# A change to a kernel

A Trainium2 kernel in Tile. Each change is traced through the code before it is run; then its result is given, and at the end why.

## The inputs

From the reference program:

~~~python
D_MODEL = 1024
BATCH = 1
SEQ = 1024
DEPTH = 1
PLE_DIM = 256
N_DIFF_HEADS = 8
DIFF_HEAD_DIM = 64
DIFF_V_DIM = 2 * DIFF_HEAD_DIM
N_RET_HEADS = 4
RET_KEY_DIM = 128
RET_VAL_DIM = 2 * RET_KEY_DIM
D_FF = 4 * D_MODEL
Q_BLOCK = 128
RET_CHUNK = 128
EPS = 1e-6
DIFF_QK_W = N_DIFF_HEADS * 2 * DIFF_HEAD_DIM
DIFF_V_W = N_DIFF_HEADS * DIFF_V_DIM
RET_QK_W = N_RET_HEADS * RET_KEY_DIM
RET_V_W = N_RET_HEADS * RET_VAL_DIM
IN_SPLITS = (DIFF_QK_W, DIFF_QK_W, DIFF_V_W,
             RET_QK_W, RET_QK_W, RET_V_W, RET_V_W,
             D_MODEL, D_MODEL)
D_IN = sum(IN_SPLITS)
kernel_name = "hybrid_diffattn_retention_gated_block"
_drawn_inputs = setup_inputs
def setup_inputs(seed: int = 0) -> dict:
    key = jax.random.key(seed)
    ks = jax.random.split(key, 24)
    f32 = jnp.float32
    nrm = lambda k, shape, s: (jax.random.normal(k, shape, f32) * s)
    gain = lambda k, shape: 1.0 + 0.02 * jax.random.normal(k, shape, f32)
    L = DEPTH
    return {
        "x": nrm(ks[0], (BATCH, SEQ, D_MODEL), 1.0),
        "p": nrm(ks[1], (DEPTH, BATCH, SEQ, PLE_DIM), 1.0),
        "g_mix": gain(ks[2], (L, D_MODEL)),
        "w_in": nrm(ks[3], (L, D_MODEL, D_IN), D_MODEL ** -0.5),
        "lam_q1": nrm(ks[4], (L, DIFF_HEAD_DIM), 0.1),
        "lam_k1": nrm(ks[5], (L, DIFF_HEAD_DIM), 0.1),
        "lam_q2": nrm(ks[6], (L, DIFF_HEAD_DIM), 0.1),
        "lam_k2": nrm(ks[7], (L, DIFF_HEAD_DIM), 0.1),
        "g_diff_sub": gain(ks[8], (L, DIFF_V_DIM)),
        "g_ret_sub": gain(ks[9], (L, N_RET_HEADS, RET_VAL_DIM)),
        "w_branch_diff": nrm(ks[10], (L, DIFF_V_W, D_MODEL), DIFF_V_W ** -0.5),
        "w_branch_ret": nrm(ks[11], (L, RET_V_W, D_MODEL), RET_V_W ** -0.5),
        "w_out": nrm(ks[12], (L, D_MODEL, D_MODEL), D_MODEL ** -0.5),
        "g_mlp": gain(ks[13], (L, D_MODEL)),
        "w_ff1": nrm(ks[14], (L, D_MODEL, D_FF), D_MODEL ** -0.5),
        "w_ff2": nrm(ks[15], (L, D_FF, D_MODEL), D_FF ** -0.5),
        "g_ple": gain(ks[16], (L, D_MODEL)),
        "w_ple_gate": nrm(ks[17], (L, D_MODEL, D_MODEL), D_MODEL ** -0.5),
        "w_ple": nrm(ks[18], (L, PLE_DIM, D_MODEL), PLE_DIM ** -0.5),
        "g_final": gain(ks[19], (D_MODEL,)),
    }
def setup_inputs(seed=0):
    import zlib
    import numpy as np
    out = dict(_drawn_inputs(seed))
    spreads = {}
    factors = {'g_mix': 2.93,
     'lam_k1': 4.391,
     'lam_q2': 4.605,
     'g_diff_sub': 178.721,
     'g_ret_sub': 75.953,
     'g_mlp': 10.022,
     'g_ple': 200.0,
     'g_final': 22.994,
     'p': 8.0,
     'w_ple_gate': 8.0,
     'w_ple': 8.0}
    for name, (base, spread) in spreads.items():
        noise = np.random.default_rng([zlib.crc32(name.encode()), seed]).standard_normal(out[name].shape)
        drawn = base * np.exp(spread * noise) if base else spread * noise
        out[name] = __import__('jax').numpy.asarray(drawn.astype(out[name].dtype))
    for name, factor in factors.items():
        out[name] = (out[name] * factor).astype(out[name].dtype)
    return out
~~~

## The kernel

This version passes the check below. Parts that the changes do not touch are left out, as marked.

~~~python
import math
from contextlib import ExitStack
import numpy as np
import concourse.bass as bass
import concourse.tile as tile
from concourse import mybir
from concourse._compat import with_exitstack
F32 = mybir.dt.float32
F32R = mybir.dt.float32r
AF = mybir.ActivationFunctionType
ALU = mybir.AluOpType
AX = mybir.AxisListType
PSUM = bass.MemoryType.PSUM
DRAM = bass.MemoryType.DRAM
P = 128
S = 1024
D = 1024
KT = D // P
ST = S // P
HALF = 512
HA = 8
HR = 4
DV = 256
DFF = 4096
DPLE = 256
EPS = 1e-6
LAM_INIT = 0.8 - 0.6 * math.exp(0.0)
C_QA, C_KA, C_VA, C_QR, C_KR, C_VR, C_GR, C_GA, C_GG = (
# ... lines 29 to 34 stand in the diff
    ret = np.zeros((P, HR, 3, P), np.float64)
    for h in range(HR):
        g = GAMMA[h]
        ret[:, h, 0, :] = (g ** (pos + 1.0))[None, :]
# ... lines 39 to 45 stand in the diff
        "alibi": np.ascontiguousarray(alibi.astype(np.float32)),
    }
@with_exitstack
def block_kernel(ctx: ExitStack, tc: tile.TileContext, t):
    nc = tc.nc
    count = [0]
    def uid(s):
        count[0] += 1
        return f"{s}_{count[0]}"
    big = ctx.enter_context(tc.tile_pool(name="big", bufs=1))
    small = ctx.enter_context(tc.tile_pool(name="small", bufs=1))
    pp = ctx.enter_context(tc.tile_pool(name="pp", bufs=2, space=PSUM))
    dram = ctx.enter_context(tc.tile_pool(name="dram", bufs=1, space=DRAM))
    def slot(tag, dt=F32, shape=(P, 2048), bufs=1):
        return big.tile(list(shape), dt, name=uid(tag), tag=tag, bufs=bufs)
    BANKS = {"mm": 2, "qk": 3, "sm": 2, "po": 1}
    def bank(tag="mm"):
        return pp.tile([P, HALF], F32, name=uid(tag), tag=tag, bufs=BANKS[tag])
    yr_d = dram.tile([P, KT, S], F32, name="yr_d")
    ya_d = dram.tile([P, KT, S], F32, name="ya_d")
    gt_d = dram.tile([P, 16, S], F32, name="gt_d")
    ident = small.tile([P, P], F32, name="ident")
    eps = small.tile([P, 1], F32, name="eps")
    mhalf = small.tile([P, 8], F32, name="mhalf")
    ones = small.tile([P, P], F32R, name="ones")
    gmlp = small.tile([P, KT], F32, name="gmlp")
    gple = small.tile([P, KT], F32, name="gple")
    gret = small.tile([P, KT], F32, name="gret")
    gdif = small.tile([P, 1], F32, name="gdif")
    lam2 = small.tile([P, 4], F32, name="lam2")
    neglam = small.tile([P, 1], F32, name="neglam")
    def stat(n=1):
        return small.tile([P, 8], F32, name=uid("stat"), tag="stat", bufs=16)[:, 0:n]
    def split(src, hi, lo, scale=None):
        if scale is None:
            nc.scalar.copy(out=hi, in_=src)
            nc.vector.tensor_tensor(out=lo, in0=src, in1=hi.bitcast(F32), op=ALU.subtract)
        else:
# ... lines 84 to 120 stand in the diff
        it = iter(tags)
        for half in range(2):
            row = []
            for quad in range(2):
                hi = slot(next(it), F32R).rearrange("p (k s) -> p k s", k=4)
                lo = slot(next(it), F32R).rearrange("p (k s) -> p k s", k=4)
                row.append((hi, lo))
            out.append(row)
        return out
    def act_at(act, half, kt):
        hi, lo = act[half][kt // 4]
        return hi[:, kt % 4, :], lo[:, kt % 4, :]
    def t_steps(act, half, wh, wl, evac):
        ps = bank()
        for kt in range(KT):
            ah, al = act_at(act, half, kt)
            nc.tensor.matmul(out=ps, lhsT=wh(kt), rhs=ah, start=(kt == 0), stop=False)
            nc.tensor.matmul(out=ps, lhsT=wh(kt), rhs=al, start=False, stop=False)
            nc.tensor.matmul(out=ps, lhsT=wl(kt), rhs=ah, start=False, stop=(kt == KT - 1))
            if kt == KT - 1:
                evac(ps)
            if kt % 2:
                yield
    def n_steps(act, st, wh, wl, ps):
        half, o = st // 4, (st % 4) * P
        for kt in range(KT):
            ah, al = act_at(act, half, kt)
            ah, al = ah[:, o:o + P], al[:, o:o + P]
            nc.tensor.matmul(out=ps, lhsT=ah, rhs=wh(kt), start=(kt == 0), stop=False)
            nc.tensor.matmul(out=ps, lhsT=ah, rhs=wl(kt), start=False, stop=False)
            nc.tensor.matmul(out=ps, lhsT=al, rhs=wh(kt), start=False, stop=(kt == KT - 1))
            if kt % 4 == 3:
                yield
    def run(steps):
        for _ in steps:
            pass
    queue = []
    def fill(n):
        while n > 0 and queue:
            try:
                next(queue[0])
                n -= 1
            except StopIteration:
                queue.pop(0)
    def drain():
        fill(1 << 30)
    def rstd_of(ss, n):
        w = ss.shape[1]
        ms = stat(w)
        nc.vector.tensor_scalar(out=ms, in0=ss, scalar1=1.0 / n, scalar2=EPS, op0=ALU.mult, op1=ALU.add)
        r = stat(w)
        nc.gpsimd.tensor_tensor(out=r, in0=ms, in1=mhalf[:, 0:w], op=ALU.pow)
        return r
    def norm_rows(x, xn):
        ss = stat()
        nc.scalar.activation(out=xn, in_=x, func=AF.Square, accum_out=ss)
        r = rstd_of(ss, D)
        nc.vector.tensor_scalar(out=xn, in0=x, scalar1=r, scalar2=None, op0=ALU.mult)
    def norm_turn(xn, gcol, act, half, kts):
        for kt in kts:
            ps = bank("sm")
# ... lines 182 to 184 left out
            hi, lo = act_at(act, half, kt)
            split(ps, hi, lo, scale=gcol[:, kt:kt + 1])
    def halves(tags):
        tiles = [slot(s).rearrange("p (a d) -> p a d", a=2) for s in tags]
        return lambda st: tiles[st // 2][:, st % 2, :]
    def hs(half):
        return slice(half * HALF, (half + 1) * HALF)
    x_d = t["x"][0]
    w_in = t["w_in"][0]
    T_TAGS = [f"T{i}" for i in range(8)]
    nc.sync.dma_start(out=ident, in_=t["ident"])
    nc.vector.memset(eps, EPS)
    nc.vector.memset(mhalf, -0.5)
    hT = act_tiles(T_TAGS)
    x0, xn0 = halves(("S0", "S1", "S2", "S3")), halves(("S7", "S8", "S9", "S10"))
    gbc = slot("Gb", F32, (P, D))
    def load_x0(st):
        nc.sync.dma_start(out=x0(st), in_=x_d[st * P:(st + 1) * P, :])
    def norm_st(st):
        xn = xn0(st)
        ss = stat()
        nc.scalar.activation(out=xn, in_=x0(st), func=AF.Square, accum_out=ss)
        r = rstd_of(ss, D)
        nc.vector.scalar_tensor_tensor(out=xn, in0=x0(st), scalar=r, in1=gbc, op0=ALU.mult, op1=ALU.mult)
        o = (st % 4) * P
        for quad in range(2):
            ps = bank("sm").rearrange("p (k s) -> p k s", s=P)
            for k in range(4):
                kt = quad * 4 + k
                nc.tensor.transpose(out=ps[:, k, :], in_=xn[:, kt * P:(kt + 1) * P], identity=ident)
            hi, lo = hT[st // 4][quad]
            split(ps, hi[:, :, o:o + P], lo[:, :, o:o + P])
    def load_constants():
        for dst, name in ((gmlp, "g_mlp"), (gple, "g_ple")):
            nc.sync.dma_start(out=dst, in_=t[name][0].rearrange("(k p) -> p k", p=P))
        nc.sync.dma_start(out=gret, in_=t["g_ret_sub"][0].rearrange("h (e p) -> p (h e)", p=P))
        nc.sync.dma_start(out=gdif, in_=t["g_diff_sub"][0].rearrange("(k p) -> p k", p=P))
        nc.vector.tensor_scalar(out=gdif, in0=gdif, scalar1=1.0 - LAM_INIT, scalar2=None, op0=ALU.mult)
        onesf = slot("S11")
        lamt = onesf[:, HALF:HALF + 256].rearrange("p (a d) -> p a d", a=4)
        nc.vector.memset(onesf[:, 0:P], 1.0 / P)
        nc.vector.tensor_copy(out=ones, in_=onesf[:, 0:P])
        for i, name in enumerate(("lam_q1", "lam_k1", "lam_q2", "lam_k2")):
            nc.sync.dma_start(out=lamt[:, i, :], in_=t[name].broadcast_to([P, 64]))
        for i in range(2):
            nc.vector.tensor_tensor(out=lamt[:, 2 * i, :], in0=lamt[:, 2 * i, :],
                                    in1=lamt[:, 2 * i + 1, :], op=ALU.mult)
            nc.vector.tensor_reduce(out=lam2[:, i:i + 1], in_=lamt[:, 2 * i, :], axis=AX.X, op=ALU.add)
        nc.scalar.activation(out=lam2[:, 2:4], in_=lam2[:, 0:2], func=AF.Exp)
        nc.vector.tensor_tensor(out=neglam, in0=lam2[:, 3:4], in1=lam2[:, 2:3], op=ALU.subtract)
        nc.vector.tensor_scalar(out=neglam, in0=neglam, scalar1=-LAM_INIT, scalar2=None, op0=ALU.add)
        rt = slot("S11").rearrange("p (h c n) -> p h c n", h=HR, n=P)[:, :, 0:3, :]
        nc.sync.dma_start(out=rt, in_=t["ret_tab"])
        return rt
    def cols_steps(act, w, c0, evac):
        wh, wl = load_cols(w, c0)
        for half in range(2):
            for u in range(2):
                yield from t_steps(act, half, lambda kt: wh[:, kt, u * P:(u + 1) * P],
                                   lambda kt: wl[:, kt, u * P:(u + 1) * P], lambda ps: evac(u, half, ps))
    def gate_steps(g):
        def evac(u, half, ps):
            o = slot("Ga", F32, (P, HALF), bufs=2)
            nc.scalar.copy(out=o, in_=ps)
            nc.sync.dma_start(out=gt_d[:, 2 * g + u, hs(half)], in_=o)
        return cols_steps(hT, w_in, C_GA + g * 256, evac)
    def qk_steps(cq, ck, evac):
# ... lines 252 to 261 stand in the diff
                if before:
                    before(st + a)
                steps = n_steps(hT, st + a, lambda kt: wh[:, kt, :], lambda kt: wl[:, kt, :], ps[:, a, :])
                next(steps)
                yield
                run(steps)
                if a == 1:
                    evac(st, ps)
                yield
    def bc4(a):
        return a[:, None, :].broadcast_to([P, 4, P])
    rtab = []
    def ret_qk(h):
        qd = slot("S0", F32R).rearrange("p (a s) -> p a s", a=2)
        kd = slot("S1", F32R).rearrange("p (a s) -> p a s", a=2)
        tmp = slot("S2").rearrange("p (a s) -> p a s", a=2)
        def evac(a, half, ps):
            f = tmp[:, a, hs(half)]
            nc.vector.tensor_tensor(
                out=f.rearrange("p (c n) -> p c n", n=P), in0=ps.rearrange("p (c n) -> p c n", n=P),
                in1=bc4(rtab[0][:, h, a, :]), op=ALU.mult)
            dst = kd if a else qd
            split(f, dst[:, 0, hs(half)], dst[:, 1, hs(half)])
        return (qd, kd, tmp), qk_steps(C_QR + h * P, C_KR + h * P, evac)
    def ret_kn(tmp):
        kn = slot("S3", F32R).rearrange("p (a c k) -> p a c k", a=2, k=P)
        for half in range(2):
            pt = bank("sm").rearrange("p (c k) -> p c k", k=P)
            for j in range(4):
                c = half * 4 + j
# ... lines 292 to 302 stand in the diff
            nc.scalar.activation(out=sg[:, st:st + 2, :], in_=ps, func=AF.Silu)
        return sg, v_steps(C_GR + h * DV, evac)
    PASSES = ((0, 0), (0, 1), (1, 0))
    def ret_scores(h, qd, kd):
        sT = slot("S7", F32R).rearrange("p (a c n) -> p a c n", a=2, n=P)
        s8 = slot("S8")
        st_f = s8[:, 0:S].rearrange("p (c n) -> p c n", n=P)
        for half in range(2):
            ps = bank("sm").rearrange("p (c n) -> p c n", n=P)
            four = slice(half * 4, half * 4 + 4)
            for j in range(4):
                cs = slice((half * 4 + j) * P, (half * 4 + j + 1) * P)
                for i, (x, y) in enumerate(PASSES):
                    nc.tensor.matmul(out=ps[:, j, :], lhsT=kd[:, x, cs], rhs=qd[:, y, cs],
                                     start=(i == 0), stop=(i == 2))
            nc.vector.tensor_tensor(out=st_f[:, four, :], in0=ps, in1=bc4(rtab[0][:, h, 2, :]), op=ALU.mult)
            split(st_f[:, four, :], sT[:, 0, four, :], sT[:, 1, four, :])
        return sT, s8[:, S:S + 2 * DV].rearrange("p (a e) -> p a e", a=2)
    def ret_chain(h, qd, kn, v, sg, sT, rfs):
        rsp = slot("Gb", F32R, (P, 1024)).rearrange("p (a b e) -> p a b e", a=2, b=2)
        ob = slot("S9").rearrange("p (c e) -> p c e", e=DV)
        gc = float(GAMMA[h] ** P)
        ss = stat(8)
        def update(c):
            up = bank("sm")[:, 0:DV]
            for i, (x, y) in enumerate(PASSES):
# ... lines 329 to 332 left out
            else:
                nc.vector.scalar_tensor_tensor(out=new, in0=rfs[:, (c - 1) % 2, :], scalar=gc, in1=up,
                                               op0=ALU.mult, op1=ALU.add)
            split(new, rsp[:, 0, c % 2, :], rsp[:, 1, c % 2, :])
        update(0)
        for c in range(ST):
            cs = slice(c * P, (c + 1) * P)
            if c % 2 == 0:
                ps = bank("qk").rearrange("p (a e) -> p a e", a=2)
# ... lines 342 to 344 left out
            for i, (l, r) in enumerate(mm):
                nc.tensor.matmul(out=ps[:, c % 2, :], lhsT=l, rhs=r, start=(i == 0), stop=(i == len(mm) - 1))
            if 0 < c + 1 < ST - 1:
                update(c + 1)
            nc.scalar.activation(out=ob[:, c, :], in_=ps[:, c % 2, :], func=AF.Square, accum_out=ss[:, c:c + 1])
            nc.vector.tensor_tensor(out=sg[:, c, :], in0=ps[:, c % 2, :], in1=sg[:, c, :], op=ALU.mult)
            fill(1)
        r = rstd_of(ss, DV)
        for c in range(ST):
            nc.vector.tensor_scalar(out=ob[:, c, :], in0=sg[:, c, :], scalar1=r[:, c:c + 1], scalar2=None, op0=ALU.mult)
        return ob
    def ret_turn(h, ob):
        yT = slot("S10").rearrange("p (e s) -> p e s", e=2)
        for e in range(2):
            for half in range(2):
                pt = bank("sm")
                for j in range(4):
                    nc.tensor.transpose(out=pt[:, j * P:(j + 1) * P],
                                        in_=ob[:, half * 4 + j, e * P:(e + 1) * P], identity=ident)
                nc.scalar.activation(out=yT[:, e, hs(half)], in_=pt, func=AF.Copy,
                                     scale=gret[:, h * 2 + e:h * 2 + e + 1])
# ... lines 366 to 374 stand in the diff
                src = ps[B64[c], :]
                if a == 0:
                    hi = qs[B64[c], c, sl]
                    nc.scalar.activation(out=hi, in_=src, func=AF.Copy, scale=0.125)
                    nc.vector.scalar_tensor_tensor(
                        out=qs[B64[1 - c], c, sl], in0=src, scalar=0.125, in1=hi.bitcast(F32),
                        op0=ALU.mult, op1=ALU.subtract)
                else:
                    for d in range(2):
                        nc.scalar.copy(out=kh[B64[d], c, sl], in_=src)
# ... lines 385 to 487 stand in the diff
                load_x0(i)
            norm_st(0)
        if st + 1 < ST:
            norm_st(st + 1)
        if st == ST - 2:
# ... lines 493 to 499 stand in the diff
    kn = ret_kn(qkd[2])
    for h in range(HR):
        if h:
            v, steps = ret_v(h)
            run(steps)
        sg, steps = ret_gr(h)
        for _ in range(4):
            next(steps)
        sT, rfs = ret_scores(h, qkd[0], qkd[1])
        run(steps)
        if h + 1 < HR:
# ... lines 511 to 518 stand in the diff
        drain()
# ... lines 520 to 545 stand in the diff
            nt = 2 * g + u
            sg = slot("Ga", F32, (P, HALF), bufs=2)
            nc.sync.dma_start(out=sg, in_=gt_d[:, gbase + nt, hs(half)])
            nc.scalar.activation(out=sg, in_=sg, func=AF.Sigmoid)
            finish(nt, half, ps, sg, mixr[g][:, u, hs(half)])
        return cols_steps(act, w, g * 256, evac)
# ... lines 552 to 558 stand in the diff
        yr.extend(act_tiles(T_TAGS))
# ... lines 560 to 572 stand in the diff
    def fin_a(nt, half, ps, sg, m):
        nc.vector.tensor_tensor(out=sg, in0=ps, in1=sg, op=ALU.mult)
        nc.vector.tensor_tensor(out=sg, in0=sg, in1=m, op=ALU.add)
# ... lines 576 to 586 stand in the diff
            ps = bank()
            run(n_steps(mixed, st, lambda kt: wq[kt // 4][0][:, kt % 4, :], lambda kt: wq[kt // 4][1][:, kt % 4, :], ps))
            xa = xs(st)[:, n0:n0 + HALF]
            nc.vector.tensor_tensor(out=xa, in0=ps, in1=xa, op=ALU.add)
            if n0:
                norm_rows(xs(st), xn(st))
                if st == 4:
                    h2T = act_tiles(T_TAGS)
                if st in (5, 6):
                    norm_turn(xn, gmlp, h2T, 0, range((st - 5) * 4, (st - 4) * 4))
    for c in range(DFF // 256):
        w1h, w1l = load_cols(t["w_ff1"][0], c * 256)
        w2h, w2l = load_pair(t["w_ff2"][0], c * 256)
        uh, ul = [slot(s, F32R).rearrange("p (k s) -> p k s", k=2) for s in SIDE[2 * (c % 2):2 * (c % 2) + 2]]
        for half in range(2):
            for f in range(2):
                def evac(ps):
                    r = slot("Ga", F32, (P, HALF), bufs=2)
                    nc.scalar.activation(out=r, in_=ps, func=AF.Relu)
                    nc.vector.scalar_tensor_tensor(out=r, in0=ps, scalar=0.0, in1=r, op0=ALU.max, op1=ALU.mult)
                    split(r, uh[:, f, hs(half)], ul[:, f, hs(half)])
                run(t_steps(h2T, half, lambda kt: w1h[:, kt, f * P:(f + 1) * P],
                            lambda kt: w1l[:, kt, f * P:(f + 1) * P], evac))
# ... lines 610 to 624 stand in the diff
            nc.sync.dma_start(out=gfin, in_=t["g_final"].unsqueeze(0).broadcast_to([P, D]))
        last = c == DFF // 256 - 1
        for st in range(ST):
            ss_ = slice(st * P, (st + 1) * P)
            for n0 in (0, HALF):
                ps = bank("qk")
                mm = [(a[:, k, ss_], w[:, k, n0:n0 + HALF]) for k in range(2)
                      for a, w in ((uh, w2h), (uh, w2l), (ul, w2h))]
                for i, (l, r) in enumerate(mm):
                    nc.tensor.matmul(out=ps, lhsT=l, rhs=r, start=(i == 0), stop=(i == len(mm) - 1))
                xa = xs(st)[:, n0:n0 + HALF]
                nc.vector.tensor_tensor(out=xa, in0=ps, in1=xa, op=ALU.add)
            if last:
                if st == 0:
                    xn = halves(SIDE)
                    h3T = act_tiles(T_TAGS)
                norm_rows(xs(st), xn(st))
                if st in (5, 6):
                    norm_turn(xn, gple, h3T, 0, range((st - 5) * 4, (st - 4) * 4))
    ss_a = stat(8)
    for n0 in (0, HALF):
        wq = [load_quad(t["w_ple_gate"][0], quad, n0, SIDE[2 * quad:2 * quad + 2] if n0 else None) for quad in range(2)]
        for st in range(ST):
            ss_ = slice(st * P, (st + 1) * P)
            pe = bank("qk")
            mm = [(a[:, k, ss_], w[:, k, n0:n0 + HALF]) for k in range(2)
                  for a, w in ((pT[0], wph), (pT[0], wpl), (pT[1], wph))]
            for i, (l, r) in enumerate(mm):
                nc.tensor.matmul(out=pe, lhsT=l, rhs=r, start=(i == 0), stop=(i == len(mm) - 1))
            ps = bank()
            run(n_steps(h3T, st, lambda kt: wq[kt // 4][0][:, kt % 4, :], lambda kt: wq[kt // 4][1][:, kt % 4, :], ps))
            if n0 == 0 and st < 2:
                norm_turn(xn, gple, h3T, 1, range(st * 4, st * 4 + 4))
            sg = slot("Ga", F32, (P, HALF), bufs=2)
            nc.scalar.activation(out=sg, in_=ps, func=AF.Sigmoid)
            nc.vector.tensor_tensor(out=sg, in0=pe, in1=sg, op=ALU.mult)
            xa = xs(st)[:, n0:n0 + HALF]
            nc.vector.tensor_tensor(out=xa, in0=sg, in1=xa, op=ALU.add)
# ... lines 663 to 671 stand in the diff
            r = rstd_of(ss, D)
            for m0 in (0, HALF):
                nc.vector.scalar_tensor_tensor(out=ob[:, m0:m0 + HALF], in0=xs(st)[:, m0:m0 + HALF], scalar=r,
                                               in1=gfin[:, m0:m0 + HALF], op0=ALU.mult, op1=ALU.mult)
                nc.sync.dma_start(out=t["out"][0, ss_, m0:m0 + HALF], in_=ob[:, m0:m0 + HALF])
_INS = ["x", "p", "g_mix", "w_in", "lam_q1", "lam_k1", "lam_q2", "lam_k2", "g_diff_sub", "g_ret_sub",
        "w_branch_diff", "w_branch_ret", "w_out", "g_mlp", "w_ff1", "w_ff2", "g_ple", "w_ple_gate",
        "w_ple", "g_final"]
def kernel(**inputs):
    import concourse.bacc as bacc
    from concourse.bass_utils import run_bass_kernel_spmd
    nc = bacc.Bacc("TRN2", target_bir_lowering=False, num_devices=1, dynamic_dma_scratch_size=2048)
    arrays, t = {}, {}
    given = {name: np.ascontiguousarray(inputs[name]) for name in _INS}
    given.update(shape_constants())
    for name, a in given.items():
        arrays[f"in_{name}"] = a
        t[name] = nc.dram_tensor(f"in_{name}", a.shape, mybir.dt.from_np(a.dtype), kind="ExternalInput").ap()
    t["out"] = nc.dram_tensor("out_0", (1, S, D), F32, kind="ExternalOutput").ap()
# ... lines 691 to 694 left out
~~~

## The check

Each version is built for the chip and then run in the instruction-level simulator with its race detector on. The run must end, and the outputs must be finite and agree with the reference within bounds. A version can fail by a data race, a semaphore race, a deadlock, NaN or inf, wrong values, a read of memory that it has not written, or a refusal by the build. The simulator fills memory that was never written with NaN and refuses most reads of bytes that still belong to an earlier tile. Tile gives a tile its slot at its first write; tiles of one tag take their slots in the order in which the code first writes them, while other ready work may be reordered; a deadlock over slots is found when the kernel is built.

## Change 1, to the kernel above

~~~diff
--- before.py
+++ after.py
@@ -29,6 +29,9 @@
     0, 1024, 2048, 3072, 3584, 4096, 5120, 6144, 7168)
 GAMMA = [1.0 - 2.0 ** (-5.0 - h) for h in range(HR)]
 MASKED = -1e30
+GATES = (1, 2, 1, 2, 1, 1, 0)
+PLAN = [(2, 3, 4, 5, 7, 8, 9, 10)] * 5 + [(2, 2, 3, 4, 4, 5, 5, 7), (3, 3, 4, 5, 5, 6, 6, 7), (3, 3, 4, 4, 4, 5, 5, 7)]
+LAST = 6
 def shape_constants():
     ident = np.eye(P, dtype=np.float32)
     pos = np.arange(P, dtype=np.float64)
@@ -39,7 +42,7 @@
         ret[:, h, 1, :] = (P ** -0.5 * g ** (P - 1.0 - pos))[None, :]
         ret[:, h, 2, :] = (pos[:, None] <= pos[None, :]) * g ** (-float(P))
     dist = 896.0 + pos[:, None] - np.arange(S, dtype=np.float64)[None, :]
-    alibi = np.stack([np.where(dist >= 0, -(2.0 ** -(h + 1.0)) * dist, MASKED) for h in range(HA)])
+    alibi = np.where(dist >= 0, -0.5 * dist, MASKED)
     return {
         "ident": ident,
         "ret_tab": np.ascontiguousarray(ret.astype(np.float32)),
@@ -84,37 +87,34 @@
             nc.scalar.activation(out=hi, in_=src, func=AF.Copy, scale=scale)
             nc.vector.scalar_tensor_tensor(
                 out=lo, in0=src, scalar=scale, in1=hi.bitcast(F32), op0=ALU.mult, op1=ALU.subtract)
-    def load_w(parts, tags=None, pieces=1):
-        raw = slot("raw", bufs=2)
-        for dst, src in parts:
-            nc.sync.dma_start(out=dst(raw), in_=src)
+    def load_w(sources, tags=None):
         hi = slot(tags[0], F32R) if tags else slot("wh", F32R, bufs=2)
         lo = slot(tags[1], F32R) if tags else slot("wl", F32R, bufs=2)
-        n = 2048 // pieces
-        for i in range(pieces):
-            c = slice(i * n, (i + 1) * n)
-            split(raw[:, c], hi[:, c], lo[:, c])
+        for i, src in enumerate(sources):
+            raw = raw_tile()
+            nc.sync.dma_start(out=raw.rearrange("p (a n) -> p a n", n=src.shape[-1]), in_=src)
+            c = slice(i * 1024, (i + 1) * 1024)
+            split(raw, hi[:, c], lo[:, c])
         return hi, lo
-    def w_cols(w, c0, n, k0=0, k1=KT):
+    def raw_tile():
+        return slot("raw", F32, (P, 1024), bufs=3)
+    def w_block(w, c0, n, k0, k1):
         return w[k0 * P:k1 * P, c0:c0 + n].rearrange("(kt p) n -> p kt n", p=P)
-    def load_cols(w, c0, pieces=1):
+    def load_cols(w, c0):
         f = lambda a: a.rearrange("p (kt n) -> p kt n", n=256)
-        n = KT // pieces
-        parts = [(lambda r, i=i: f(r)[:, i * n:(i + 1) * n, :], w_cols(w, c0, 256, i * n, (i + 1) * n))
-                 for i in range(pieces)]
-        hi, lo = load_w(parts, pieces=pieces)
+        hi, lo = load_w([w_block(w, c0, 256, 0, 4), w_block(w, c0, 256, 4, 8)])
         return f(hi), f(lo)
     def load_qk(cq, ck):
         f = lambda a: a.rearrange("p (a kt n) -> p a kt n", a=2, n=P)
-        hi, lo = load_w([(lambda r: f(r)[:, 0], w_cols(w_in, cq, P)), (lambda r: f(r)[:, 1], w_cols(w_in, ck, P))])
+        hi, lo = load_w([w_block(w_in, ck, P, 0, KT), w_block(w_in, cq, P, 0, KT)])
         return f(hi), f(lo)
     def load_quad(w, quad, n0, tags=None):
-        f = lambda r: r.rearrange("p (k n) -> p k n", k=4)
-        hi, lo = load_w([(f, w_cols(w, n0, HALF, quad * 4, quad * 4 + 4))], tags)
+        f = lambda a: a.rearrange("p (k n) -> p k n", k=4)
+        hi, lo = load_w([w_block(w, n0, HALF, quad * 4 + k, quad * 4 + k + 2) for k in (0, 2)], tags)
         return f(hi), f(lo)
     def load_pair(w, r0, tags=None):
-        f = lambda r: r.rearrange("p (k n) -> p k n", k=2)
-        hi, lo = load_w([(f, w[r0:r0 + 256, :].rearrange("(k p) n -> p k n", p=P))], tags)
+        f = lambda a: a.rearrange("p (k n) -> p k n", k=2)
+        hi, lo = load_w([w_block(w, 0, D, r0 // P + k, r0 // P + k + 1) for k in (0, 1)], tags)
         return f(hi), f(lo)
     def act_tiles(tags):
         out = []
@@ -252,10 +252,10 @@
         wh, wl = load_qk(cq, ck)
         for a in (1, 0):
             for half in range(2):
-                yield from t_steps(hT, half, lambda kt: wh[:, a, kt, :], lambda kt: wl[:, a, kt, :],
+                yield from t_steps(hT, half, lambda kt: wh[:, 1 - a, kt, :], lambda kt: wl[:, 1 - a, kt, :],
                                    lambda ps: evac(a, half, ps))
-    def v_steps(c0, evac, before=None, pieces=1):
-        wh, wl = load_cols(w_in, c0, pieces)
+    def v_steps(c0, evac, before=None):
+        wh, wl = load_cols(w_in, c0)
         for st in range(0, ST, 2):
             ps = bank().rearrange("p (a n) -> p a n", a=2)
             for a in range(2):
@@ -292,11 +292,11 @@
                 nc.tensor.transpose(out=pt[:, j, :], in_=tmp[:, 1, c * P:(c + 1) * P], identity=ident)
             split(pt, kn[:, 0, half * 4:half * 4 + 4, :], kn[:, 1, half * 4:half * 4 + 4, :])
         return kn
-    def ret_v(h, before=None, pieces=1):
+    def ret_v(h, before=None):
         vh = slot("S4", F32R).rearrange("p (c e) -> p c e", e=DV)
         vl = slot("S5", F32R).rearrange("p (c e) -> p c e", e=DV)
         return (vh, vl), v_steps(C_VR + h * DV, lambda st, ps: split(ps, vh[:, st:st + 2, :], vl[:, st:st + 2, :]),
-                                 before, pieces)
+                                 before)
     def ret_gr(h):
         sg = slot("S6").rearrange("p (c e) -> p c e", e=DV)
         def evac(st, ps):
@@ -366,9 +366,9 @@
         nc.sync.dma_start(out=yr_d[:, h * 2:h * 2 + 2, :], in_=yT)
     B64 = (slice(0, 64), slice(64, 128))
     def att_qk(h):
-        qs = slot("S0", F32R).rearrange("p (c s) -> p c s", c=2)
-        kh = slot("S1", F32R).rearrange("p (c s) -> p c s", c=2)
-        kl = slot("S2", F32R).rearrange("p (c s) -> p c s", c=2)
+        qs, kh, kl = [slot(s, F32R).rearrange("p (c s) -> p c s", c=2)
+                      for s in (("S0", "S1", "S2"), ("S9", "S10", "S11"))[h % 2]]
+        qkh[h] = qs, kh, kl
         def evac(a, half, ps):
             sl = hs(half)
             for c in range(2):
@@ -385,103 +385,103 @@
                     for d in range(2):
                         nc.vector.tensor_tensor(out=kl[B64[d], c, sl], in0=src,
                                                 in1=kh[B64[c], c, sl].bitcast(F32), op=ALU.subtract)
-        return (qs, kh, kl), qk_steps(C_QA + h * P, C_KA + h * P, evac)
+        yield from qk_steps(C_QA + h * P, C_KA + h * P, evac)
     def att_v(pair):
-        vh = slot("S3", F32R).rearrange("p (c e) -> p c e", e=256)
-        vl = slot("S4", F32R).rearrange("p (c e) -> p c e", e=256)
-        return (vh, vl), v_steps(C_VA + pair * 256,
-                                 lambda st, ps: split(ps, vh[:, st:st + 2, :], vl[:, st:st + 2, :]))
-    def att_core(h, qs, kh, kl, vh, vl, plan, at_tags):
-        bias = slot("Gb", F32, (P, S))
-        nc.sync.dma_start(out=bias, in_=t["alibi"][h])
+        vh, vl = [slot(s, F32R).rearrange("p (c e) -> p c e", e=256) for s in ("S3", "S4")]
+        vhl[pair] = vh, vl
+        yield from v_steps(C_VA + pair * 256,
+                           lambda st, ps: split(ps, vh[:, st:st + 2, :], vl[:, st:st + 2, :]))
+    qkh, vhl, probs, turned, po = {}, {}, {}, {}, {}
+    bias = []
+    def scores(b):
+        h, i = b // ST, b % ST
+        qs, kh, kl = qkh[h]
+        if b == 0:
+            bias.append(slot("Gb", F32, (P, S)))
+            nc.sync.dma_start(out=bias[0], in_=t["alibi"])
+        elif i == 0:
+            nc.scalar.mul(out=bias[0], in_=bias[0], mul=0.5)
+        w = (i + 1) * P
+        qsl = slice(i * P, (i + 1) * P)
+        mx, z = stat(4), stat(2)
+        pr = slot(("S5", "S6")[i % 2]).rearrange("p (c k) -> p c k", c=2)
+        for c in range(2):
+            for k0 in range(0, w, HALF):
+                kw = min(HALF, w - k0)
+                n = k0 // HALF
+                ps = bank("qk")[:, 0:kw]
+                for m, kk in enumerate((kh, kl)):
+                    nc.tensor.matmul(out=ps, lhsT=qs[:, c, qsl], rhs=kk[:, c, k0:k0 + kw],
+                                     start=(m == 0), stop=(m == 1))
+                nc.vector.tensor_tensor_reduce(
+                    out=pr[:, c, k0:k0 + kw], in0=ps, in1=bias[0][:, S - w + k0:S - w + k0 + kw], scale=-1.0,
+                    scalar=mx[:, 2 * c:2 * c + 1] if n else 3e38, op0=ALU.add, op1=ALU.min,
+                    accum_out=mx[:, 2 * c + n:2 * c + n + 1])
+            pc = pr[:, c, 0:w]
+            nc.scalar.activation(out=pc, in_=pc, func=AF.Exp, scale=-1.0,
+                                 bias=mx[:, 2 * c + n:2 * c + n + 1], accum_out=z[:, c:c + 1])
+        rz = stat(2)
+        nc.vector.reciprocal(out=rz, in_=z)
+        p0, p1 = pr[:, 0, 0:w], pr[:, 1, 0:w]
+        nc.gpsimd.tensor_scalar(out=p1, in0=p1, scalar1=rz[:, 1:2], scalar2=neglam, op0=ALU.mult, op1=ALU.mult)
+        nc.vector.scalar_tensor_tensor(out=p0, in0=p0, scalar=rz[:, 0:1], in1=p1, op0=ALU.mult, op1=ALU.add)
+        probs[b] = p0
+    def turn(b):
+        i, g = b % ST, b // 2
+        if b % 2 == 0:
+            turned[g] = [slot(s, F32R).rearrange("p (k q) -> p k q", q=256) for s in ("S7", "S8")]
+        ath, atl = turned[g]
+        q = slice(b % 2 * P, b % 2 * P + P)
+        for k0 in range(0, i + 1, 4):
+            n = min(4, i + 1 - k0)
+            tp = bank("sm").rearrange("p (k q) -> p k q", q=P)[:, 0:n, :]
+            for k in range(n):
+                nc.tensor.transpose(out=tp[:, k, :], in_=probs[b][:, (k0 + k) * P:(k0 + k + 1) * P], identity=ident)
+            split(tp, ath[:, k0:k0 + n, q], atl[:, k0:k0 + n, q])
+    def weigh(g):
+        h = g // 4
+        if g % 2 == 0:
+            po[g // 2] = bank("po")
+        vh, vl = vhl[h // 2]
+        ath, atl = turned[g]
         eo = (h % 2) * P
-        probs, turned, po = {}, {}, {}
-        def scores(i):
-            w = (i + 1) * P
-            qsl = slice(i * P, (i + 1) * P)
-            mx, z = stat(4), stat(2)
-            pr = slot(("S5", "S6")[i % 2]).rearrange("p (c k) -> p c k", c=2)
-            for c in range(2):
-                for k0 in range(0, w, HALF):
-                    kw = min(HALF, w - k0)
-                    n = k0 // HALF
-                    ps = bank("qk")[:, 0:kw]
-                    for m, kk in enumerate((kh, kl)):
-                        nc.tensor.matmul(out=ps, lhsT=qs[:, c, qsl], rhs=kk[:, c, k0:k0 + kw],
-                                         start=(m == 0), stop=(m == 1))
-                    nc.vector.tensor_tensor_reduce(
-                        out=pr[:, c, k0:k0 + kw], in0=ps, in1=bias[:, S - w + k0:S - w + k0 + kw], scale=-1.0,
-                        scalar=mx[:, 2 * c:2 * c + 1] if n else 3e38, op0=ALU.add, op1=ALU.min,
-                        accum_out=mx[:, 2 * c + n:2 * c + n + 1])
-                pc = pr[:, c, 0:w]
-                nc.scalar.activation(out=pc, in_=pc, func=AF.Exp, scale=-1.0,
-                                     bias=mx[:, 2 * c + n:2 * c + n + 1], accum_out=z[:, c:c + 1])
-            rz = stat(2)
-            nc.vector.reciprocal(out=rz, in_=z)
-            p0, p1 = pr[:, 0, 0:w], pr[:, 1, 0:w]
-            nc.gpsimd.tensor_scalar(out=p1, in0=p1, scalar1=rz[:, 1:2], scalar2=neglam, op0=ALU.mult, op1=ALU.mult)
-            nc.vector.scalar_tensor_tensor(out=p0, in0=p0, scalar=rz[:, 0:1], in1=p1, op0=ALU.mult, op1=ALU.add)
-            probs[i] = p0
-        def turn(i):
-            g, b = i // 2, i % 2
-            if b == 0:
-                tags = at_tags[g % len(at_tags)]
-                turned[g] = [slot(s, F32R).rearrange("p (k q) -> p k q", q=256) for s in tags]
-            ath, atl = turned[g]
-            for k0 in range(0, i + 1, 4):
-                n = min(4, i + 1 - k0)
-                tp = bank("sm").rearrange("p (k q) -> p k q", q=P)[:, 0:n, :]
-                for k in range(n):
-                    nc.tensor.transpose(out=tp[:, k, :], in_=probs[i][:, (k0 + k) * P:(k0 + k + 1) * P],
-                                        identity=ident)
-                split(tp, ath[:, k0:k0 + n, b * P:(b + 1) * P], atl[:, k0:k0 + n, b * P:(b + 1) * P])
-        def weigh(g):
-            if g % 2 == 0:
-                po[g // 2] = bank("po")
-            ath, atl = turned[g]
-            nkt = 2 * g + 2
-            for k in range(nkt):
-                q0 = P if k == nkt - 1 else 0
-                out = po[g // 2][:, (g % 2) * 256 + q0:(g % 2) * 256 + 256]
-                for n, (v, a) in enumerate(((vh, ath), (vh, atl), (vl, ath))):
-                    nc.tensor.matmul(out=out, lhsT=v[:, k, eo:eo + P], rhs=a[:, k, q0:256],
-                                     start=(k == 0 and n == 0), stop=(k == nkt - 1 and n == 2))
-        def squares(j):
-            o = slot("o", F32, (P, HALF))
-            sq = slot("sq", F32, (P, HALF))
-            nc.vector.tensor_copy(out=o, in_=po[j])
-            nc.scalar.activation(out=sq, in_=po[j], func=AF.Square)
-            s11 = slot("S11", F32R).rearrange("p (a q) -> p a q", a=4)
-            split(sq, s11[:, 0, :], s11[:, 1, :])
-            return o, sq, s11
-        def finish(j, o, rt, s11):
-            pm = bank("sm")
-            nc.tensor.matmul(out=pm, lhsT=ones, rhs=s11[:, 0, :], start=True, stop=False)
-            nc.tensor.matmul(out=pm, lhsT=ones, rhs=s11[:, 1, :], start=False, stop=True)
-            nc.scalar.activation(out=rt, in_=pm, func=AF.Sqrt, bias=eps)
-            for k in range(4):
-                nc.vector.reciprocal(out=rt[:, k * P:(k + 1) * P], in_=rt[:, k * P:(k + 1) * P])
-            nc.vector.scalar_tensor_tensor(out=o, in0=o, scalar=gdif, in1=rt, op0=ALU.mult, op1=ALU.mult)
-            nc.sync.dma_start(out=ya_d[:, h, hs(j)], in_=o)
-        scores(0)
+        nkt = 2 * (g % 4) + 2
+        for k in range(nkt):
+            q0 = P if k == nkt - 1 else 0
+            out = po[g // 2][:, (g % 2) * 256 + q0:(g % 2) * 256 + 256]
+            for n, (v, a) in enumerate(((vh, ath), (vh, atl), (vl, ath))):
+                nc.tensor.matmul(out=out, lhsT=v[:, k, eo:eo + P], rhs=a[:, k, q0:256],
+                                 start=(k == 0 and n == 0), stop=(k == nkt - 1 and n == 2))
+    def squares(j):
+        o = slot("o", F32, (P, HALF))
+        sq = slot("sq", F32, (P, HALF))
+        nc.vector.tensor_copy(out=o, in_=po[j])
+        nc.scalar.activation(out=sq, in_=po[j], func=AF.Square)
+        s2 = slot("s2", F32R, (P, 1024)).rearrange("p (a q) -> p a q", a=2)
+        split(sq, s2[:, 0, :], s2[:, 1, :])
+        return j, o, sq, s2
+    def finish(j, o, rt, s2):
+        pm = bank("sm")
+        nc.tensor.matmul(out=pm, lhsT=ones, rhs=s2[:, 0, :], start=True, stop=False)
+        nc.tensor.matmul(out=pm, lhsT=ones, rhs=s2[:, 1, :], start=False, stop=True)
+        nc.scalar.activation(out=rt, in_=pm, func=AF.Sqrt, bias=eps)
+        for k in range(4):
+            nc.vector.reciprocal(out=rt[:, k * P:(k + 1) * P], in_=rt[:, k * P:(k + 1) * P])
+        nc.vector.scalar_tensor_tensor(out=o, in0=o, scalar=gdif, in1=rt, op0=ALU.mult, op1=ALU.mult)
+        nc.sync.dma_start(out=ya_d[:, j // 2, hs(j % 2)], in_=o)
+    def att_tile(b, n):
+        if b + 1 < HA * ST:
+            scores(b + 1)
         late = None
-        for i in range(ST):
-            if i + 1 < ST:
-                scores(i + 1)
-            if i in (2, 4, 6):
-                weigh(i // 2 - 1)
-                if i == 4:
-                    late = squares(0)
-            fill(plan[i])
-            turn(i)
-            if late:
-                finish(0, *late)
-                late = None
-        fill(plan[8])
-        weigh(3)
-        late = squares(1)
-        fill(plan[9])
-        finish(1, *late)
+        if b % 2 == 0 and b:
+            weigh(b // 2 - 1)
+            if b % 4 == 0:
+                late = squares(b // 4 - 1)
+        fill(n)
+        if b < HA * ST:
+            turn(b)
+        if late:
+            finish(*late)
     def start_st(st):
         if st == 0:
             for i in range(1, ST):
@@ -493,7 +493,7 @@
             rtab.append(load_constants())
     load_x0(0)
     nc.sync.dma_start(out=gbc, in_=t["g_mix"].broadcast_to([P, D]))
-    v, steps = ret_v(0, start_st, pieces=2)
+    v, steps = ret_v(0, start_st)
     run(steps)
     qkd, steps = ret_qk(0)
     run(steps)
@@ -511,8 +511,7 @@
             nxt, steps = ret_qk(h + 1)
             queue.append(steps)
         else:
-            qk, steps = att_qk(0)
-            queue.append(steps)
+            queue.append(att_qk(0))
         ob = ret_chain(h, qkd[0], kn, v, sg, sT, rfs)
         fill(4)
         ret_turn(h, ob)
@@ -520,26 +519,11 @@
         if h + 1 < HR:
             qkd = nxt
             kn = ret_kn(qkd[2])
-    PLAN = (1, 1, 1, 1, 2, 2, 3, 5, 2, 3)
-    v, steps = att_v(0)
-    run(steps)
-    for h in range(HA - 1):
-        queue.append(gate_steps(h))
-        nxt, steps = att_qk(h + 1)
-        queue.append(steps)
-        if h % 2:
-            nv, steps = att_v(h // 2 + 1)
-            queue.append(steps)
-        att_core(h, *qk, *v, PLAN, (("S7", "S8"), ("S9", "S10")))
-        drain()
-        qk = nxt
-        if h % 2:
-            v = nv
     def reload(src, act, half):
-        for quad in range(2):
-            raw = slot("raw", bufs=2).rearrange("p (k s) -> p k s", k=4)
-            nc.sync.dma_start(out=raw, in_=src[:, quad * 4:quad * 4 + 4, hs(half)])
-            split(raw, *act[half][quad])
+        for k in range(0, KT, 2):
+            raw = raw_tile().rearrange("p (k s) -> p k s", k=2)
+            nc.sync.dma_start(out=raw, in_=src[:, k:k + 2, hs(half)])
+            split(raw, *[a[:, k % 4:k % 4 + 2, :] for a in act[half][k // 4]])
     mixr = {}
     def branch_steps(act, w, gbase, g, finish):
         def evac(u, half, ps):
@@ -552,7 +536,7 @@
     def fin_r(nt, half, ps, sg, m):
         nc.vector.tensor_tensor(out=m, in0=ps, in1=sg, op=ALU.mult)
     def ret_branch(g):
-        mixr[g] = slot(("S9", "S10", "S0", "S1")[g]).rearrange("p (u s) -> p u s", u=2)
+        mixr[g] = slot(("S0", "S1", "S2", "S9")[g]).rearrange("p (u s) -> p u s", u=2)
         yield from branch_steps(yr, t["w_branch_ret"][0], 8, g, fin_r)
     yr = []
     def reload_yr():
@@ -560,13 +544,26 @@
         for half in range(2):
             reload(yr_d, yr, half)
         yield
-    queue.append(gate_steps(HA - 1))
-    queue.append(reload_yr())
-    for g in range(4):
-        queue.append(ret_branch(g))
-    att_core(HA - 1, *qk, *v, (2, 2, 3, 3, 3, 4, 3, 4, 2, 3), (("S7", "S8"),))
+    gates = iter(range(8))
+    scores(0)
+    for h in range(HA):
+        if h % 2 == 0:
+            queue.append(att_v(h // 2))
+        if h + 1 < HA:
+            queue.append(att_qk(h + 1))
+            for _ in range(GATES[h]):
+                queue.append(gate_steps(next(gates)))
+        if h == HA - 2:
+            queue.append(reload_yr())
+            for g in range(4):
+                queue.append(ret_branch(g))
+        for i in range(ST):
+            att_tile(h * ST + i, PLAN[h][i])
+        if h < HA - 2:
+            drain()
+    att_tile(HA * ST, LAST)
     drain()
-    ya = act_tiles(["S2", "S3", "S4", "S5", "S6", "S7", "S8", "S11"])
+    ya = act_tiles(["S3", "S4", "S5", "S6", "S7", "S8", "S10", "S11"])
     for half in range(2):
         reload(ya_d, ya, half)
     mixed = act_tiles(T_TAGS)
@@ -576,11 +573,11 @@
         split(sg, *act_at(mixed, half, nt))
     for g in range(4):
         run(branch_steps(ya, t["w_branch_diff"][0], 0, g, fin_a))
-    SIDE = ("S2", "S5", "S8", "S11")
+    SIDE = ("S5", "S8", "S10", "S11")
     xs = halves(("S3", "S4", "S6", "S7"))
     for st in range(ST):
         nc.sync.dma_start(out=xs(st), in_=x_d[st * P:(st + 1) * P, :])
-    xn = halves(("S9", "S10", "S0", "S1"))
+    xn = halves(("S9", "S0", "S1", "S2"))
     for n0 in (0, HALF):
         wq = [load_quad(t["w_out"][0], quad, n0, SIDE[2 * quad:2 * quad + 2] if n0 else None) for quad in range(2)]
         for st in range(ST):
@@ -610,15 +607,16 @@
                 if c == 0 and half == 0:
                     norm_turn(xn, gmlp, h2T, 1, range(f * 4, f * 4 + 4))
         if c == 1:
-            pn = slot("raw", bufs=2).rearrange("p (c e) -> p c e", e=DPLE)
-            nc.sync.dma_start(out=pn, in_=t["p"][0, 0].rearrange("(c p) e -> p c e", p=P))
-            pT = [slot(s, F32R).rearrange("p (k s) -> p k s", k=2) for s in ("S9", "S10")]
-            for k in range(2):
-                for half in range(2):
+            pT = [slot(s, F32R).rearrange("p (k s) -> p k s", k=2) for s in ("S9", "S2")]
+            p_d = t["p"][0, 0].rearrange("(c p) e -> p c e", p=P)
+            for half in range(2):
+                pn = raw_tile().rearrange("p (c e) -> p c e", e=DPLE)
+                nc.sync.dma_start(out=pn, in_=p_d[:, half * 4:half * 4 + 4, :])
+                for k in range(2):
                     pt = bank("sm")
                     for j in range(4):
                         nc.tensor.transpose(out=pt[:, j * P:(j + 1) * P],
-                                            in_=pn[:, half * 4 + j, k * P:(k + 1) * P], identity=ident)
+                                            in_=pn[:, j, k * P:(k + 1) * P], identity=ident)
                     split(pt, pT[0][:, k, hs(half)], pT[1][:, k, hs(half)])
             wph, wpl = load_pair(t["w_ple"][0], 0, ("S0", "S1"))
             gfin = slot("Gb", F32, (P, D))
@@ -663,9 +661,7 @@
             if n0 == 0:
                 nc.scalar.activation(out=sg, in_=xa, func=AF.Square, accum_out=ss_a[:, st:st + 1])
                 continue
-            if st % 2 == 0:
-                obt = slot("raw", bufs=2).rearrange("p (a d) -> p a d", a=2)
-            ob = obt[:, st % 2, :]
+            ob = raw_tile()
             ss = stat()
             nc.scalar.activation(out=sg, in_=xa, func=AF.Square, accum_out=ss)
             nc.vector.tensor_tensor(out=ss, in0=ss, in1=ss_a[:, st:st + 1], op=ALU.add)
~~~

### Trace

1. The hunks, in order.
- Constants: `GATES`, `PLAN` (8 rows of 8), `LAST`.
- `alibi` becomes one [128,1024] table at slope 0.5.
- `load_w`: two sources, each through a [128,1024] `raw` tile with bufs=3; the loaders are rewritten; `load_qk` puts k first.
- `qk_steps` indexes `1 - a`; `pieces` is dropped from `v_steps` and `ret_v`.
- `att_qk` becomes a generator, tags S0–S2 or S9–S11 by head parity, and fills `qkh`.
- `att_v` becomes a generator and fills `vhl`; `att_core` is flattened into `scores`, `turn`, `weigh`, `squares`, `finish`, `att_tile` over b = 0..64; new tag `s2`; `turned` always uses S7/S8; the bias is halved in place.
- The old head loop is removed; `reload` moves two kt at a time.
- `mixr` tags become S0, S1, S2, S9.
- New head loop with queue, `fill`, `drain`; new tags for `ya`, `SIDE`, `xn`, `pT`; `pn` and `ob` come from `raw_tile()`.

2. Do the loaders keep shapes and order? Each source is 1024 floats per partition: 4×256, 8×128, 2×512, 1×1024. Chunk i fills columns i·1024 onward, which matches each view `f`. In `load_qk` chunk 0 is `ck`, so a = 1 (k) reads index 0 and a = 0 reads index 1. The pairing holds for `ret_qk` too.

3. Space. `raw` goes from 2×8 KiB to 3×4 KiB, a saving of 4 KiB; `s2` adds 4 KiB. The total is unchanged.

4. Generator lengths, counted in yields. `t_steps` yields at odd kt: 4. `qk_steps`, `gate_steps` and `ret_branch`: 4×4 = 16. `v_steps`: 4 st pairs × 2 × 2 = 16, with `evac(st)` at yields 4, 8, 12, 16. `reload_yr`: 1. In `qk_steps` the evacs come at yields 4 (k half 0), 8 (k half 1), 12 (q half 0), 16 (q half 1). The old plan summed to 21 and left the rest to `drain()`. That is consistent, since nothing then read `nxt` before the drain.

5. Bias. b = 0 loads slope 2^-1; `nc.scalar.mul(..., mul=0.5)` runs at b = 8, 16, …, 56, giving 2^-(h+1), exact. All reads for head h are written before it, because `scores(8h+7)` is called in `att_tile(8h+6)`. The mask shrinks to −1e30/128, still overwhelming. The earlier `Gb` tile `rsp` has its last reader in `ret_chain(3)`.

6. Is q/k of head h+1 written before `scores(8h+8)`, called at the start of `att_tile(8h+7)`? Only the fills of i = 0..6 count. That call reads q columns 0:128 and k columns 0:128, so it needs yield 12 of `att_qk`.
- h = 0, 2, 4: plan sum 2+3+4+5+7+8+9 = 38, queue `att_v` 16 + `att_qk` 16 = 32. Done.
- h = 1, 3: `att_qk` first, 16 ≤ 38.
- h = 5: 2+2+3+4+4+5+5 = 25 ≥ 16.
- h = 6: 3+3+4+5+5+6+6 = 32, exactly `att_v(3)` plus `att_qk(7)`; yield 32 follows the last evac.
Head 0 is drained at the end of the retention loop. No score reads ahead of its writer.

7. Is v written before `weigh`? At even h, local group gl needs k < 2gl+2, so `att_v` yield 4(gl+1). It is called at i = 2gl+2 before that tile's fill.
- Row (2,3,4,5,…): cumulative 5 ≥ 4, 14 ≥ 8, 29 ≥ 12.
- h = 6: 6 ≥ 4, 15 ≥ 8, 26 ≥ 12.
Local group 3 runs in the next head's tile 0. For the odd head's last group, `weigh(b//2-1)` at b = 16 reads `vhl[0]` and precedes `fill(n)`, which starts `att_v(1)` and retakes S3/S4. Reader first, then the new tile.

8. S7/S8 with one slot each. At b = 2, `weigh(0)` reads `turned[0]`, then `turn(2)` allocates `turned[1]`. `turn(b)` writes k = 0..i for its q half. For gl = 3, the even tile (i = 6) covers k 0..6 and the odd tile k 0..7; `q0 = P` at k = 7 skips the unwritten part. S5/S6: `scores(b+1)` retakes the slot of `probs[b-1]`, already turned in `att_tile(b-1)`.

9. `po`, one bank. b = 2 opens `po[0]` (g = 0); b = 4 runs g = 1 and `squares(0)`; b = 6 opens `po[1]`; b = 8 runs g = 3 and `squares(1)`; b = 64 runs g = 31 and `squares(15)`. The second group's start clears written-bits, not data, as the Trainium skill's "PSUM — Partial Sum Buffer" states, and the first group has finished accumulating. `ya_d[:, j // 2, hs(j % 2)]` for j = 15 is head 7, half 1. `o`, `sq`, `s2` are read by `finish` in the same call, ahead of the next `squares`.

10. q/k tags. `att_qk(1)` takes S9, S10, S11 during h = 0. `ob` and `yT` were finished in `ret_turn(3)`; `rt` (S11) was last read in `ret_scores(3)`, and S11 no longer serves `squares`. `att_qk(h+1)` retakes the tags of head h−1, whose last score was written in `att_tile(8(h-1)+6)`.

11. Can `mixr` take a slot whose old tile is still read later in program order? Head 7's plan: cumulative 3, 6, 10, 14, 18, 23, 28, 35, then `LAST` 6 gives 41. Head 6's last fill is 7: `GATES[6] = 0`, so `reload_yr` takes 1 and `ret_branch(0)` takes 6. S0 (head 6 q) is first written at its yield 4, after `scores(55)` in `att_tile(54)`. Remaining: 10 yields for g = 0, g = 1 ends at 26, g = 2 at 42. So g = 3, on S9 (head 7 q, read until `scores(63)` in `att_tile(62)`), starts only in the final `drain()`. No slot cycle forms.

12. `reload_yr` retakes the T tags in `att_tile(55)`, after `att_qk(7)`, the last reader of `hT`. Gates: 1+2+1+2+1+1 = 8, all drained by h = 5, so `gt_d` is complete before the branch loads. `wh`/`wl` (bufs=2) are used by one generator at a time.

13. `reload`: k = 0, 2 fill quad 0 at rows 0:2 and 2:4; k = 4, 6 fill quad 1. Each raw tile is 2×512.

14. Tail tags. `ya` uses S3–S8, S10, S11, disjoint from `mixr` (S0, S1, S2, S9); S3/S4/S7/S8 are freed by `weigh(31)`. `xs`, `SIDE`, `xn` are disjoint sets. `xn` is last read at c = 0; at c = 1 `pT` takes S9/S2 and `wph`/`wpl` S0/S1. `uh`/`ul` alternate S5/S8 and S10/S11, clear of these. At c = 15, `xn = halves(SIDE)` puts st = 4 on S10 while `uh` there is read through st = 7. Is that a cycle? The matmuls for st 5–7 need `qk` banks freed by VectorE adds; the passing tags (S8, S11) had the same position, and the scheduler places the slot-blocked write later, as other ready work may be reordered. `norm_turn` half 0 at st 5, 6 needs only tiles on S5 and S8, which are free. The lines that assign `h2T` timing are unchanged.

15. `pn`: half h holds chunks 4h..4h+3, indexed `j`, output to `hs(half)`. `ob` is a [128,1024] tile per st, each half written before its store.

16. New operands. The in-place ScalarE multiply is on SBUF fp32. DMA views keep the last dim contiguous, and dtypes match (F32 to F32). The GpSimd op touches SBUF only.

17. Weighing. No fault follows from any step. The riskiest new access is `reload_yr` retaking the `hT` tags and `scores(56)` reading head 7's q/k at h = 6, both closed by the plan row `(3, 3, 4, 5, 5, 6, 6, 7)`, whose first seven entries sum to exactly 32. The next risk is a slot cycle found at build. The version is expected to pass.

Verdict before the run: it passes the check (chance of passing: 82 in 100).

### Result

The version passed the check.

## Why change 1 passed

A near version read memory that it had not written, or went out of bounds:

~~~text
RuntimeError: Attempt to read data for sbuf tensor S9_1087_8410 (id: 618) accessed memory that's potentially conflicting with
  - S9_846_6938 (line 63, id: 484)
~~~

From that version to this one:

~~~diff
--- before.py
+++ after.py
@@ -31,5 +31,5 @@
 MASKED = -1e30
 GATES = (1, 2, 1, 2, 1, 1, 0)
-PLAN = [(2, 3, 4, 5, 7, 8, 9, 10)] * 5 + [(2, 2, 3, 4, 4, 5, 5, 7)] * 2 + [(3, 3, 4, 4, 4, 5, 5, 7)]
+PLAN = [(2, 3, 4, 5, 7, 8, 9, 10)] * 5 + [(2, 2, 3, 4, 4, 5, 5, 7), (3, 3, 4, 5, 5, 6, 6, 7), (3, 3, 4, 4, 4, 5, 5, 7)]
 LAST = 6
 def shape_constants():
@@ -554,5 +554,5 @@
             for _ in range(GATES[h]):
                 queue.append(gate_steps(next(gates)))
-        else:
+        if h == HA - 2:
             queue.append(reload_yr())
             for g in range(4):
@@ -560,5 +560,5 @@
         for i in range(ST):
             att_tile(h * ST + i, PLAN[h][i])
-        if h + 1 < HA:
+        if h < HA - 2:
             drain()
     att_tile(HA * ST, LAST)
~~~

For the q/k writes the tightest place is the hand-over from head 6 to head 7. `att_tile` calls `scores(b + 1)` before `fill(n)`, so `scores(56)` in `att_tile(55)` sees only the first seven fills of head 6. That head's queue holds `att_v(3)` (16 yields) and then `att_qk(7)`. Its first q evacuation, which writes `qs` on tag S9, comes at its yield 12, total 28.

In the near version head 6 used the row `(2, 2, 3, 4, 4, 5, 5, 7)`, whose first seven entries sum to 25. `att_qk(7)` had then run 9 yields: k was written, q was not. The new S9 tile had no slot yet, because Tile assigns one at the first write.

The check's rule decides the case: most reads of bytes that still belong to an earlier tile are refused. The message shows such a read, S9_1087 against S9_846. The message does not name them, but by the code they are head 7's `qs` and the S9 tile before it, head 5's `qs`. The `drain()` after the head comes too late, since `scores(56)` is traced inside the loop.

The row `(3, 3, 4, 5, 5, 6, 6, 7)` sums to 32 over seven entries, at least 28, which keeps the read behind the write. Heads 0, 2 and 4 have 38. Odd heads queue `att_qk` first and need 12.

On a chip. No chip run of this version is shown, and a pass in the simulator leaves that open.

The trace in hindsight. Step 6 decided it: 32 fills at h = 6 against the q write at total yield 28, the count that fell to 25 in the near version.

Step 11 holds: g = 2 ends at 42 and the fills give 41, so g = 3 starts only in the final `drain()`. Step 14 holds: at c = 15 `uh`/`ul` sit on S10 and S11, and `xn` for st 0–3 sits on S5 and S8. Step 17 credits the plan row too widely: `reload_yr` follows `att_qk(7)` by queue order whatever the row, which closes only the read in `scores(56)`.

Step 10's last reader of `rt` assumes that the left-out lines of `ret_chain` do not read it, and step 14's reads in `norm_turn` stand in left-out lines. Step 14's slot-cycle argument leaned on the passing code; the build settles it.

To carry over. When a loop is flattened so that the next head's first read is traced before the end-of-head `drain()`, sum the `fill` counts that precede that read for every head and compare them with the yield at which the queued generator first writes the tile, counting the generators queued ahead of it.
